# A change to a kernel

A Trainium2 kernel in raw Bass. Each change is traced through the code before it is run; then its result is given, and at the end why.

## The inputs

From the reference program:

~~~python
D_MODEL = 1024
BATCH = 1
SEQ = 512
DEPTH = 1
N_MIXERS = 2
HEAD_DIM = 64
MIX_WIDTH = 3 * D_MODEL // 4
MEM_WIDTH = D_MODEL - MIX_WIDTH
MEM_HEADS = 4
MEM_HEAD_DIM = MEM_WIDTH // MEM_HEADS
MEM_TOKENS = 256
RWKV_HEADS = MIX_WIDTH // HEAD_DIM
DECAY_LORA = 64
ICLR_LORA = 64
GATE_LORA = 128
RWKV_COLS = 3 * MIX_WIDTH + DECAY_LORA + ICLR_LORA + GATE_LORA
RWKV_IN = RWKV_COLS + MEM_WIDTH
DIFF_HEADS = MIX_WIDTH // (2 * HEAD_DIM)
DIFF_IN = 3 * MIX_WIDTH + MEM_WIDTH
D_FF = 4 * D_MODEL
N_RWKV_LAYERS = (DEPTH + N_MIXERS - 1) // N_MIXERS
N_DIFF_LAYERS = DEPTH // N_MIXERS
Q_BLOCK = 128
RMS_EPS = 1e-6
GN_EPS = 64e-5
GRID_W = 64
NA_HEADS = 8
NA_KH_MAX = 8
NA_KW = 16
NA_QCB = NA_KW
NA_SPAN = 2 * NA_KW
SW_HEADS = 8
SW_KV_HEADS = 2
SW_WINDOW = 128
SW_BLOCK = 128
T5_BUCKETS = 32
T5_MAX_DIST = 128
FFN_HIDDEN = -(-8 * D_MODEL // (3 * 256)) * 256
A_W = NA_HEADS * HEAD_DIM
B_QW = SW_HEADS * HEAD_DIM
B_KVW = SW_KV_HEADS * HEAD_DIM
IN_WIDTH = sum(IN_WIDTHS)
def setup_inputs(seed=0):
    out = dict(first_inputs(seed))
    for name, value in second_inputs(seed + 1).items():
        if name != "x":
            out[name + "_2"] = value
    return out
def setup_inputs(seed=0):
    import zlib
    import numpy as np
    out = dict(_drawn_inputs(seed))
    spreads = {}
    factors = {'mem_norm_g': 8.0,
     'mem_q_norm_g': 8.0,
     'mem_k_norm_g': 8.0,
     'rw_w2': 5.353,
     'rw_a0': 3.283,
     'rw_k_k': 2.709,
     'rw_lnx_b': 8.0,
     'norm_mix_2': 5.753,
     'q_norm_a_2': 8.0,
     'k_norm_a_2': 8.0,
     'rpb_a_2': 8.0,
     'q_norm_b_2': 8.0,
     'k_norm_b_2': 8.0,
     'sink_b_2': 8.0,
     't5_table_2': 8.0,
     'norm_ffn_2': 8.0}
    for name, (base, spread) in spreads.items():
        noise = np.random.default_rng([zlib.crc32(name.encode()), seed]).standard_normal(out[name].shape)
        drawn = base * np.exp(spread * noise) if base else spread * noise
        out[name] = jnp.asarray(drawn.astype(out[name].dtype))
    for name, factor in factors.items():
        out[name] = (out[name] * factor).astype(out[name].dtype)
    return out
~~~

## The kernel

This version passes the check below. Parts that the changes do not touch are left out, as marked.

~~~python
import itertools
import numpy as np
import concourse.bass as bass
from concourse import mybir
F = mybir.dt.float32
R = mybir.dt.float32r
ALU = mybir.AluOpType
ACT = mybir.ActivationFunctionType
AXX = mybir.AxisListType.X
T = 512
NP = 6
NC = 8
# ... lines 13 to 15 left out
SOFT_ROUNDS = 2
LEVELS = (1, 2, 4, 8, 16, 32)
DECAY = 0.6065306597126334
# ... lines 19 to 24 stand in the diff
          ("level", 64 * 5), ("first", 64), ("firstt", 64), ("same", 64), ("scan", 512), ("rmseps", 1), ("gneps", 1)]
VECS = [("gmem", 8), ("gmix", 8), ("gffn", 8), ("mu", 20), ("w0", 6), ("a0", 6), ("kk", 6),
        ("ka", 6), ("rk", 6), ("lng", 6), ("lnb", 6), ("gmix2", 8), ("gffn2", 8), ("mq", 1),
        ("mk", 1), ("qa", 1), ("ka2", 1), ("qb", 1), ("kb", 1), ("sink", 8)]
def offsets(table):
    at, out = 0, {}
    for name, n in table:
# ... lines 32 to 34 left out
C_AT, NCST = offsets(CONSTS)
V_AT, NVEC = offsets(VECS)
NDER = 20 + 6 + 3 + 12 + 8 + 80
A_SPAN, A_KIND = (0, 64, 192, 256), (0, 1, 1, 2)
def b_span(n):
    return max(0, n - 1), min(4, n + 2)
class Plan:
    def __init__(self):
        self.steps, self.totals, self.numbers = [], {}, {}
    def count(self, kind, *key):
        self.totals[kind] = self.totals.get(kind, 0) + 1
        self.numbers[(kind, *key)] = self.totals[kind]
    def step(self, kind, *key):
        self.steps.append((kind, *key))
        self.count(kind, *key)
class Slots:
    def __init__(self, n):
        self.held, self.last, self.i = [False] * n, [None] * n, 0
        self.at, self.before = {}, {}
    def take(self, user):
# ... lines 55 to 60 left out
        self.at[user], self.before[user] = k, self.last[k]
        self.last[k] = user
    def give(self, user):
        self.held[self.at[user]] = False
    def keep(self, k, user):
        assert not self.held[k]
        self.held[k] = True
        self.at[user], self.before[user] = k, self.last[k]
class Tile:
# ... lines 70 to 75 stand in the diff
def turns(*gens):
    gens = list(gens)
    while gens:
        for g in list(gens):
            try:
                yield next(g)
# ... lines 82 to 97 left out
    for _ in range(n):
# ... lines 99 to 115 left out
def couples(tile):
    for _ in tile:
        next(tile, None)
        yield 1.6
def spaced(gen, took):
    for _ in gen:
        yield took
def make_plan(units):
# ... lines 124 to 129 stand in the diff
    plan.TB = tmps = Slots(4)
    plan.TC = late = Slots(4)
    state = {"loads": 0, "splits": 0, "units": 0, "lo": "wlo", "ahead": 1, "held": None}
# ... lines 133 to 135 left out
        for f in now:
            f()
    def loads(n):
# ... lines 139 to 148 stand in the diff
            state["splits"] += 1
    def unit(name):
        u = state["units"]
        assert units[u][0] == name, (units[u][0], name)
        state["units"] += 1
        splits(u + state["ahead"])
# ... lines 155 to 165 left out
    def tile(kind, key, name, ver, ks, n=T, j0=0, keep=None, hold=None, js=None, last=True,
             own=False):
# ... lines 168 to 182 left out
        if kind in ("qm", "km", "qa", "ka", "qb", "kb"):
# ... lines 184 to 187 left out
        elif kind in ("wa", "gd", "slab"):
            ftmp.take(("shift", t))
        elif kind in ("ff1", "vb"):
# ... lines 191 to 207 left out
        if kind in ("wa", "gd", "slab"):
# ... lines 209 to 212 left out
        if kind in QUERIES:
# ... lines 214 to 217 left out
        elif kind in ("km", "ka", "kb"):
# ... lines 219 to 256 left out
    def around(g1, g2, mid):
        for _ in range(8):
            next(g1)
        next(mid)
        for _ in range(3):
            next(g2)
# ... lines 263 to 311 stand in the diff
            yield from itertools.islice(k, 5)
            run(mem_rows)
            yield from k
        for u in range(2):
            w = unit(("memv", u))
# ... lines 317 to 347 left out
        yield from pipeline([item(n) for n in range(8)])
# ... lines 349 to 369 left out
    def ahead(p):
        k = projection(p, 1)
        for _ in range(4):
# ... lines 373 to 400 left out
        for kind in ("nb", "vn", "kn"):
# ... lines 402 to 433 left out
    def tail(p):
# ... lines 435 to 445 left out
        count("Ulo", "mix", p)
# ... lines 447 to 450 left out
            yield from couples(tile("qm", (i,), ("rw", 20 + i), "x", range(8)))
    mem_rows = norm(("m",))
# ... lines 453 to 484 stand in the diff
    run(filler)
    run(mem_projections())
    flush()
    flush()
    state["lo"] = "wlo_pool"
    mem_att = mem_attention()
    mix_order = (0, 1, 2, 3, 4, 6, 7, 5)
    for p in range(NP - 1):
        gens = [itertools.chain(bonus(p), *((states(p - 1), tail(p - 1)) if p else ())), ahead(p + 1)]
        filler = turns(*gens)
        blend(inverse(p), filler, FILL_PAIR[p])
        run(filler)
    outs = [tile("res", ("gffn", i), ("wo", i), "mix", mix_order, js=mix_order, own=i == 2) for i in range(3)]
    def beside():
# ... lines 499 to 505 stand in the diff
    blend(itertools.chain(inverse(NP - 1), states(NP - 1, 0.6), spaced(tail(NP - 1), 1)), filler, FILL_LAST)
# ... lines 507 to 513 stand in the diff
        if ahead_of:
            around(gens.pop(0), gens.pop(0), ahead_of.pop())
        for g in gens:
            run(g)
    for c in range(4):
        tiles(tile("ff1", (c, i), ("f1", 8 * c + i), "gffn", range(8)) for i in range(8))
        for i in range(8):
            run(tile("res", ("gmix2" if c == 3 else None, i), ("f2", c, i), ("glu1", c), range(8)))
# ... lines 522 to 529 left out
        plan.unit_end[w] = ("va", u)
# ... lines 531 to 571 left out
        yield from pipeline([item(hp, j) for hp in range(4) for j in range(4)])
# ... lines 573 to 575 left out
    for kind in range(3):
# ... lines 577 to 602 left out
        run(tile("res", ("gffn2", i), ("wo2", i), "y2", range(8)))
# ... lines 604 to 608 left out
            run(tile("last" if c == 2 else "res", (None, i), ("fd", c, i), ("glu", c), range(n)))
# ... lines 610 to 613 left out
class Waits:
    def __init__(self, e):
        self.e, self.been = e, {}
    def wait_ge(self, sem, value):
        if self.been.get(sem.name, 0) < value:
            self.been[sem.name] = value
            self.e.wait_ge(sem, value)
# ... lines 621 to 634 left out
def block_program(nc, xT, memT, wts, vecs, cst, w2a2, g2, biasA, biasB, xN, memN, out, units):
    plan = make_plan(units)
    N = lambda *key: plan.numbers[key]
    tiles = plan.tiles
    top = [16512]
    def sb(name, shape, dt=F):
        n = 4
        for d in shape[1:]:
            n *= d
        t = nc.alloc_sbuf_tensor_at(name, list(shape), dt, offset=top[0])
        top[0] += (n + 31) // 32 * 32
        return t
    def sb_at(name, shape, dt, offset):
        return nc.alloc_sbuf_tensor_at(name, list(shape), dt, offset=offset)
    banks = [nc.alloc_psum_tensor(f"bank{i}", [128, 512], F) for i in range(8)]
    D, MB, OB = banks[0:2], banks[2:7], banks[7]
    odd = MB[4]
    C_AT_BYTES = top[0]
    C, V, VD = sb("C", [128, NCST]), sb("V", [128, NVEC]), sb("VD", [128, NDER])
    H_AT = top[0]
    Hhi1, Hlo = sb("Hhi", [128, 8, T], R), sb("Hlo", [128, 8, T], R)
    U_AT = (top[0], top[0] + 16384)
# ... lines 657 to 662 stand in the diff
    slab = [sb(f"slab{i}", [128, T]) for i in range(3)]
    WA, GD = sb("WA", [128, T]), sb("GD", [128, T])
# ... lines 665 to 670 stand in the diff
    PC3 = [sb(f"PC{i}", [128, NC]) for i in range(3)]
    mst = sb("mst", [128, 32])
    low = top[0]
    memX = sb("memX", [128, 8, 256])
    memHhi, memHlo = sb("memHhi", [128, 8, 256], R), sb("memHlo", [128, 8, 256], R)
    x0 = [sb(f"x0{i}", [128, T]) for i in range(4)]
    x_rows, mem_rows = sb_at("x_rows", [128, 4, 1024], F, U_AT[0]), sb_at("mem_rows", [128, 2, 1024], F, U_AT[1])
# ... lines 678 to 680 left out
    qm = sb_at("qm", [128, 2, T], F, U_AT[0] + 6 * 2048)
    mem_end = top[0]
    top[0] = low
    wide = lambda name: sb(name, [128, NC, 128])
    narrow = lambda name: sb(name, [128, NC, 64])
# ... lines 686 to 700 stand in the diff
    srm, pTm = (r_, k_, sg), (Pi, kn)
    X = sb_at("X", [128, 8, T], F, H_AT)
    top[0] = arena
    Hhi2 = sb("Hhi2", [128, 8, T], R)
# ... lines 705 to 725 left out
    def c(name, a=0, n=None):
        o, w = C_AT[name]
        return C[:, o + a:o + a + (w if n is None else n)]
# ... lines 729 to 739 left out
    def acts(ver):
        if ver == "mem":
            return memHhi, memHlo
        if ver in ("mix", "att", "gffn2") or ver[0] == "glu1":
            return Uhi, Ulo
        return (Hhi1 if ver == "x" else Hhi2), Hlo
# ... lines 746 to 752 stand in the diff
        "evict vm_out root_out spread_out sg_out ta_out bo_out xm_out sb_out na_out nb_out sk_out vn_out kn_out "
        "t1_out gv_out xt_out xu_out yu_out uw_out pd_out phi_out yo1_out st_out yo2_out tg_out "
        "ms_out mt_out va_act va_dve as_out at_out vbt_out "
        "setup zero gd dve wide xhi xrow mrow mhi hsq lora shift_a shift sgp tap cum kf0 exp pc kksq bt rk ar bb "
# ... lines 757 to 765 left out
        kind = user[0]
        if kind in ("rs", "hn", "kk", "tn"):
# ... lines 768 to 783 left out
        if kind in TWO:
# ... lines 785 to 793 left out
    def of_unit(u):
        kind, i = plan.unit_end[u]
        if kind == "vm":
            return S["vm"], i + 1
        if kind == "va":
            return S["va"], i + 1
        return S["tile"], tile_n[i]
# ... lines 801 to 807 left out
    def lo_of(u):
        kind = plan.numbers[("lo", u)]
        return S[kind], N(kind, u)
    def tensor_program(e):
# ... lines 812 to 818 left out
        def bank(*user):
            before = plan.M.before[user]
            if before is not None:
                w.wait_ge(*out_of(before))
            return MB[plan.M.at[user]]
        def written(ver, k):
            if ver == "mem":
                w.wait_ge(S["mlo"], N("mlo", "mem", k))
# ... lines 827 to 840 left out
        def weight_block(t, i):
            x = tiles[t]
            hi, lo = acts(x.ver)
            if i == 0:
# ... lines 845 to 851 stand in the diff
                    i == 0, last)
            if last:
                p.then_inc(S["tile"])
        def vm_block(u, m, unit):
            t = vm_tile + m
# ... lines 857 to 863 stand in the diff
                xh, xl = memHhi[:, k, 128 * m:128 * m + 128], memHlo[:, k, 128 * m:128 * m + 128]
                wh, wl = whi[:, 256 * i:256 * i + 256], wlo[:, 256 * i:256 * i + 256]
# ... lines 866 to 869 left out
            if m == 1:
                p.then_inc(S["vm"])
# ... lines 872 to 878 stand in the diff
                    k = 2 * u + i
                    written("gmix2", k)
                    xh, xl = (z[:, k, 128 * j:128 * j + 128] for z in (Hhi2, Hlo))
                    wh, wl = whi[:, 512 * i:512 * i + 512], wlo[:, 512 * i:512 * i + 512]
# ... lines 883 to 886 left out
        def root(kind, *key):
# ... lines 888 to 890 left out
            w.wait_ge(S["C"], 16)
# ... lines 892 to 908 left out
        def spread(sq, n, root_key, *user):
            b = bank(*user)
            w.wait_ge(S["wide"], N("root", *root_key))
# ... lines 912 to 919 left out
        def key_rows(p):
            spread(ftmp[plan.F.at["sq", p]], T, ("f", p), "kk", p).then_inc(S["kk"])
        def group_rows(p):
            spread(z2, T, ("t", p), "tn", p).then_inc(S["tn"])
        def decay(p):
            w.wait_ge(S["w2"], 16)
# ... lines 926 to 931 left out
        def bonus(p):
# ... lines 933 to 935 left out
            mm(OB[:], c("bd64"), ftmp[plan.F.at["sq", p]][:], True, True).then_inc(S["bo"])
# ... lines 937 to 1048 left out
        def transfers(p):
# ... lines 1050 to 1053 left out
            to_features("phi", p, 128, (part(GA[q], 64, 64), part(BR[q], 0, 128))).then_inc(S["phi"])
        def outputs_within(p):
# ... lines 1056 to 1060 left out
            to_features("yo1", p, 64, (part(GA[q], 0, 64), part(BR[q], 64, 64)),
                        (part(Vn[q], 0, 64), part(RK[q], 0, 64))).then_inc(S["yo1"])
# ... lines 1063 to 1067 left out
        def state_step(p, ch):
# ... lines 1069 to 1071 left out
            if ch == 1:
                if p:
                    w.wait_ge(S["st_out"], N("st", p - 1, NC - 2))
                w.wait_ge(S["bo_out"], min(p + 2, NP))
# ... lines 1076 to 1079 left out
        def outputs_before(p):
# ... lines 1081 to 1087 left out
            x.then_inc(S["yo2"])
        def gate_rows(p):
            w.wait_ge(S["g2"], 16)
# ... lines 1091 to 1179 left out
        steps = {"mm": weight_block, "vmm": vm_block, "va": va_block, "root": root, "rs": norm_rows,
# ... lines 1181 to 1197 left out
        return x0[plan.X0.at["raw", t]] if tiles[t].kind in ("qm", "km") else tmp_of(("raw", t))
# ... lines 1199 to 1204 left out
    def ftmp_free(w, user):
        before = plan.F.before[user]
        if before is None:
            return
        kind = before[0]
        if kind == "shift":
            w.wait_ge(S["shift"], N("shift", before[1]))
        else:
            w.wait_ge(S["bo"], N("bo", before[1]))
    def tmp_free(w, user):
        ring = next(r for r in (plan.X0, plan.TB, plan.TC) if user in r.at)
        before = ring.before[user]
# ... lines 1217 to 1246 left out
    own = {}
    def number(kind, key):
        own[kind] = own.get(kind, 0) + 1
# ... lines 1250 to 1259 left out
        if x.kind in ("qm", "km", "qa", "ka", "qb", "kb"):
            number("hsq", (s[1],))
        if x.kind in ("gate", "up", "both", "g", "ff1"):
# ... lines 1263 to 1283 left out
    def vector_program(e):
        w = Waits(e)
        turn = [0]
        def own(instruction):
            turn[0] += 1
            instruction.then_inc(S["dve"])
        def own_ready():
            w.wait_ge(S["dve"], turn[0])
        def setup():
            w.wait_ge(S["V"], 16)
# ... lines 1294 to 1302 left out
        def split(u):
            lo, n = lo_of(u)
# ... lines 1305 to 1311 stand in the diff
            w.wait_ge(S["xhi"], i + 1)
            x = x0[plan.X0.at["x", i]][:]
            e.scalar_tensor_tensor(Hlo[:, i, :], x, v("gmix", i), Hhi1[:, i, :].bitcast(F), ALU.mult,
                                   ALU.subtract).then_inc(S["Hlo"])
        def mem_token(i):
            w.wait_ge(S["mhi"], i + 1)
            e.scalar_tensor_tensor(memHlo[:, i, :], memX[:, i, :], v("gmem", i), memHhi[:, i, :].bitcast(F),
                                   ALU.mult, ALU.subtract).then_inc(S["mlo"])
        def root(kind, *key):
# ... lines 1321 to 1334 left out
            if kind == "h" and tiles[key[0]].kind in QUERIES:
                q = tiles[key[0]]
                e.reciprocal(roots[q.kind][:, q.key[0], :], x).then_inc(S["wide"])
# ... lines 1338 to 1340 left out
            wide = sq[:, 0:n].rearrange("p (j x) -> p j x", x=64)
# ... lines 1342 to 1345 left out
            p.then_inc(S["wide"])
# ... lines 1347 to 1351 left out
        def evict(t):
# ... lines 1353 to 1387 left out
            elif x.kind == "ff1":
# ... lines 1389 to 1396 left out
                e.tensor_tensor(Ulo[:, i, :], z[:], Uhi[:, i, :].bitcast(F), ALU.subtract).then_inc(S["Ulo"])
# ... lines 1398 to 1422 left out
            elif x.kind == "up":
# ... lines 1424 to 1428 left out
                e.tensor_tensor(Hlo[:, i, :], z[:], Hhi2[:, i, :].bitcast(F), ALU.subtract).then_inc(S["Hlo"])
# ... lines 1430 to 1434 left out
        def gained(ver, i):
            to, lo = (Uhi, Ulo) if ver == "gffn2" else (Hhi2, Hlo)
            hi, lo, x = to[:, i, :], lo[:, i, :], X[:, i, :]
            if ver == "gmix2":
                hi, lo, x = columns(hi), columns(lo), rows(x)
# ... lines 1440 to 1467 left out
        def operands(p):
            w.wait_ge(S["exp"], 2 * p + 1)
            if p >= 2:
                w.wait_ge(S["yo2"], p - 1)
# ... lines 1472 to 1487 left out
        def score_b(p):
# ... lines 1489 to 1491 left out
            if p >= 2:
                w.wait_ge(S["uw"], p - 1)
                w.wait_ge(S["phi"], p - 1)
                w.wait_ge(S["yo1"], p - 1)
# ... lines 1496 to 1503 left out
            for h, b in enumerate(two):
                masked(of_head(BR[q], h)[:, :, 64:128], b, 64, 128, "inclneg").then_inc(S["sb_out"])
        def score_k(p):
# ... lines 1507 to 1509 left out
            if p >= 2:
                w.wait_ge(S["yo1"], p - 1)
# ... lines 1512 to 1514 left out
            for h, b in enumerate(two):
                masked(of_head(RK[p % 2], h), b, 64, 128, "inclpos").then_inc(S["sk_out"])
# ... lines 1517 to 1536 left out
        def increments(p):
            w.wait_ge(S["pd"], p + 1)
            w.wait_ge(S["pc"], p + 1)
            if p:
                w.wait_ge(S["yo2"], p)
# ... lines 1542 to 1546 left out
        def transfers(p):
            w.wait_ge(S["phi"], p + 1)
# ... lines 1549 to 1556 left out
        def outputs_before(p):
            w.wait_ge(S["yo2"], p + 1)
            w.wait_ge(S["yo1_out"], 2 * p + 2)
            e.tensor_tensor(y2[:, 64:T], y2[:, 64:T], MB[plan.M.at["yo2", p]][:, 64:T],
                            ALU.add).then_inc(S["yo2_out"])
# ... lines 1562 to 1572 left out
        def mixed_low(p):
            w.wait_ge(S["mixhi"], p + 1)
            e.tensor_tensor(Ulo[:, p, :], y2, Uhi[:, p, :].bitcast(F), ALU.subtract).then_inc(S["Ulo"])
        def head_rows(t):
            x = tiles[t]
            n, i = x.n, x.key[0] if x.key else 0
            raw, b = head_raw(t)[:, 0:n], MB[plan.M.at["hn", t]][:, 0:n]
# ... lines 1580 to 1588 left out
        def mem_scores(n):
# ... lines 1590 to 1596 left out
            w.wait_ge(S["wide"], N("root", "h", query_tile["qm"][1]))
# ... lines 1598 to 1604 left out
        def mem_turn(n):
            w.wait_ge(S["mt"], n + 1)
            w.wait_ge(S["mv"], n - 1)
            if n < 2:
                w.wait_ge(S["bk"], NP)
                w.wait_ge(S["bt"], 2 * NP)
# ... lines 1611 to 1615 left out
        def scores(n):
            ab, hp, j = n // 16, n // 4 % 4, n % 4
            a, z = span(n)
            width = 128 * (z - a)
# ... lines 1620 to 1629 left out
            w.wait_ge(S["wide"], N("root", "h", query_tile[kind][hp]))
# ... lines 1631 to 1652 left out
        def turn_weights(n):
            a, z = span(n)
            width = 128 * (z - a)
            w.wait_ge(S["at"], n + 1)
            w.wait_ge(S["av"], n - 1)
            for i in range(n // 16 + 1):
                wide = 512 if n < 16 else width
                e.tensor_copy(pT[n % 2][:, width * i:width * i + wide],
                              MB[plan.M.at["at", n, i]][:, 0:wide]).then_inc(S["at_out"])
        def attended_lo(g):
            src, hi, lo = (OB, odd)[g % 2][:], Uhi[:, g, :], Ulo[:, g, :]
            if g >= 4:
                src, hi, lo = rows(src), columns(hi), columns(lo)
            w.wait_ge(S["uhi"], g + 1)
            e.tensor_tensor(lo, src, hi.bitcast(F), ALU.subtract).then_inc(S["Ulo"])
# ... lines 1668 to 1678 left out
        steps = {"split": split, "x": token, "mx": mem_token, "root": root, "rs": norm_rows, "evict": evict,
# ... lines 1680 to 1690 left out
    def va_parts(j):
        outs = [(va[j][:], 0, 128)]
        if j < 3:
            outs.append((vs[j][0:64, :], 64, 128))
        if j:
            outs.append((vs[j - 1][64:128, :], 0, 64))
        return outs
# ... lines 1698 to 1708 stand in the diff
            w.wait_ge(S[f"xin{i % 4}"], 16 * (i // 4 + 1))
            e.activation(Hhi1[:, i, :], x, ACT.Copy, scale=v("gmix", i)).then_inc(S["xhi"])
        def row_squares(name, j):
            if name == "x":
                w.wait_ge(S[f"xrows{j // 2}"], 16)
            else:
                w.wait_ge(S["memrows"], 16)
# ... lines 1716 to 1718 left out
        def mem_token(i):
            x = memX[:, i, :]
            w.wait_ge(S[f"mem{i // 4}"], 16)
            e.activation(memHhi[:, i, :], x, ACT.Copy, scale=v("gmem", i)).then_inc(S["mhi"])
        def root(kind, *key):
# ... lines 1724 to 1727 left out
            w.wait_ge(S["wide"], r - 2)
            if kind in ("x", "m"):
                w.wait_ge(S[kind + "row"], n // 128)
                one = row_sums[kind].unsqueeze(2).broadcast_to([128, n // 128, 2])
                e.activation(st8[(r - 1) % 2][:, 0:n // 64].rearrange("p (j x) -> p j x", x=2), one, ACT.Sqrt,
                             scale=1.0 / 1024, bias=c("rmseps")).then_inc(S["root_out"])
# ... lines 1734 to 1737 left out
            scale, bias = {"f": (64.0, None), "t": (1.0, c("gneps"))}.get(kind, (1.0, c("rmseps")))
            to = st8[(r - 1) % 2][:, 0:n // 64].unsqueeze(2)
            if bias is None:
                e.activation(to, one, ACT.Sqrt, scale=scale).then_inc(S["root_out"])
            else:
                e.activation(to, one, ACT.Sqrt, scale=scale, bias=bias).then_inc(S["root_out"])
        def evict(t):
            x = tiles[t]
# ... lines 1746 to 1751 stand in the diff
                w.wait_ge(S["setup"], 1)
                if x.kind == "slab" and x.key[0]:
                    p = x.key[0] - 1
# ... lines 1755 to 1761 left out
                e.activation(dst[:], z[:], ACT.Copy,
                             scale=omu[:, j:j + 1]).then_inc(S["shift_a"])
            elif x.kind in ("qm", "km", "qa", "ka", "qb", "kb"):
                tmp_free(w, ("hsq", t))
                e.activation(head_square(t)[:, 0:n], head_raw(t)[:, 0:n], ACT.Square,
                             scale=1.0).then_inc(S["hsq"])
            elif x.kind == "res":
                gained(*x.key)
            elif x.kind == "ff1":
                w.wait_ge(S["sqr"], N("ff1", t))
                e.copy(Uhi[:, x.key[1], :], tmp_of(("raw", t))[:]).then_inc(S["ffhi"])
            elif x.kind == "g":
                dst = gates[x.key[0]]
                e.activation(dst, dst, ACT.Tanh, scale=0.5).then_inc(S["gact"])
            elif x.kind == "both":
                w.wait_ge(S["gated"], N("both", t))
                e.activation(Hhi2[:, x.key[0], :], tmp_of(("raw", t))[:], ACT.Copy,
                             scale=0.5).then_inc(S["bothhi"])
            elif x.kind == "gate":
                tmp_free(w, ("sig", t))
                e.activation(tmp_of(("sig", t))[:], tmp_of(("raw", t))[:], ACT.Sigmoid,
                             scale=1.0).then_inc(S["gsig"])
            elif x.kind == "up":
                w.wait_ge(S["sig"], 2 * N("up", t))
                e.copy(Hhi2[:, x.key[1], :], tmp_of(("sig", t - 1))[:]).then_inc(S["uphi"])
        def shift(t):
# ... lines 1788 to 1791 left out
            if kind == "wa":
                e.activation(WA[0:64, :], WA[0:64, :], ACT.Tanh, scale=1.0).then_inc(S["lora"])
            else:
                e.activation(GD[:], GD[:], ACT.Tanh, scale=0.5).then_inc(S["lora"])
        def gained(ver, i):
            to = Uhi if ver == "gffn2" else Hhi2
            hi, x = to[:, i, :], X[:, i, :]
            turn = (lambda z: z)
            if ver == "gmix2":
                hi, x, turn = columns(hi), rows(x), columns
            e.activation(hi, x, ACT.Copy, scale=v(ver, i)).then_inc(S["act"])
# ... lines 1803 to 1805 left out
            else:
                to = accb
                if ver != "gffn":
                    w.wait_ge(S["spread_out"], N("spread", "rs", "n", {"gmix2": "gffn", "gffn2": "gmix2"}[ver]))
            e.activation(turn(to[:]), x, ACT.Square, scale=1.0).then_inc(S["resq"])
        def table(function):
            w.wait_ge(S["C"], 16)
            e.activation(spare[:], c("rmseps"), function, scale=1.0)
        def decay(p):
            table(ACT.Tanh)
            w.wait_ge(S["sg"], p + 1)
            w.wait_ge(S["setup"], 1)
            e.activation(sg[:], MB[plan.M.at["sg", p]][:], ACT.Tanh, scale=0.5,
                         bias=hw0[:, p:p + 1]).then_inc(S["sg_out"])
        def rate(p):
# ... lines 1821 to 1824 left out
            e.activation(ta[:], MB[plan.M.at["ta", p]][:], ACT.Tanh, scale=0.5,
                         bias=ha0[:, p:p + 1]).then_inc(S["ta_out"])
        def exponents(p):
# ... lines 1828 to 1832 left out
            e.activation(Pp[:, :, 1:65], stk(sg), ACT.Exp, scale=-DECAY).then_inc(S["exp"])
# ... lines 1834 to 1836 left out
            e.activation(Pi[:], sg[:], ACT.Exp, scale=DECAY).then_inc(S["exp"])
        def key_square(p):
            ftmp_free(w, ("sq", p))
            w.wait_ge(S["shift"], N("shift", slab_tile[p, 1]))
            e.activation(ftmp_of(("sq", p))[:], k_[:], ACT.Square, scale=v("kk", p)).then_inc(S["kksq"])
        def turned(kind, to, last, scale=1.0):
            def step(p):
                w.wait_ge(S[kind], p + 1)
                if p == 0:
                    mem_done(w)
                if p >= 2:
                    w.wait_ge(S[last], p - 1)
                e.activation(to(p % 2), stk(MB[plan.M.at[kind, p]]), ACT.Copy, scale=scale).then_inc(S[kind + "_out"])
            return step
        def by_heads(kind, to, n, last=None):
            def step(p, *l):
                w.wait_ge(S[kind], N(kind, p, *l))
                if last and p >= 2:
                    w.wait_ge(S[last], p - 1)
                if p == 0 and kind == "na":
                    mem_done(w)
                for h in range(2):
                    b = MB[plan.M.at[(kind, p, *l, h)]]
                    e.copy(of_head(to(p % 2), h)[:, :, n], blocks(b[:, 0:4 * (n.stop - n.start)],
                                                                   n.stop - n.start)).then_inc(S[kind + "_out"])
            return step
        def outputs_within(p):
            w.wait_ge(S["yo1"], p + 1)
            if p:
                w.wait_ge(S["Ulo"], N("Ulo", "mix", p - 1))
            for g in range(2):
                to = y2.rearrange("p (c g x) -> p c g x", g=2, x=64)[:, :, g, :]
                e.copy(to, blocks(MB[plan.M.at["yo1", p, g]][:, 0:256], 64)).then_inc(S["yo1_out"])
        def group_square(p):
            w.wait_ge(S["yo2_out"], p + 1)
            e.activation(z2, y2, ACT.Square, scale=1.0).then_inc(S["zsq"])
        def gate_rows(p):
            w.wait_ge(S["tg_out"], p + 1)
            e.copy(Uhi[:, p, :], y2).then_inc(S["mixhi"])
        def mem_scores(n):
            x = mst[:, 8 * (n % 4):8 * (n % 4) + 8]
            hp, j = divmod(n, 4)
            w.wait_ge(S["wide"], N("root", "h", query_tile["qm"][1]))
            w.wait_ge(S["mmax"], n + 1)
            w.wait_ge(S["mt"], n - 2)
            if n < 3:
                w.wait_ge(S["ar"], 2 * NP)
                w.wait_ge(S["rk"], N("kk", NP - 1))
                w.wait_ge(S["bt"], 2 * NP)
            for i in range(2):
                e.activation(srm[n % 3][:, 256 * i:256 * i + 256], MB[plan.M.at["ms", n, i]][:, 0:256], ACT.Exp,
                             scale=roots["qm"][:, hp, 2 * j + i:2 * j + i + 1], bias=x[:, 2 + i:3 + i], accum_out=x[:, 4 + i:5 + i]).then_inc(S["ms_out"])
# ... lines 1889 to 1895 left out
        def mem_values(hp):
            w.wait_ge(S["mv"], 4 * hp + 4)
            e.copy(Uhi[:, 6 + hp, :], MB[plan.M.at["mpv", hp]][:]).then_inc(S["memhi"])
        def vm_out():
            w.wait_ge(S["vm"], 2)
            w.wait_ge(S["wide"], N("root", "m"))
            for m in range(2):
                e.activation(vm[:, m, :], D[(vm_first + m) % 2][:, 0:256], ACT.Copy,
                             scale=rsn[:, m:m + 1]).then_inc(S["vm_out"])
        vm_first = next(i for i, x in enumerate(tiles) if x.kind == "vm")
        def head_rows(t):
            if tiles[t].kind != "kb":
                return
            raw = head_raw(t)
# ... lines 1910 to 1914 left out
        def scores(n):
            a, z = span(n)
            width = 128 * (z - a)
# ... lines 1918 to 1925 left out
        def weights(n):
            a, z = span(n)
            width = 128 * (z - a)
# ... lines 1929 to 1934 left out
        def attended_hi(g):
            src, hi = (OB, odd)[g % 2][:], Uhi[:, g, :]
            if g >= 4:
                src, hi = rows(src), columns(hi)
            w.wait_ge(S["av"], last_av[g])
            e.copy(hi, src).then_inc(S["uhi"])
        def va_out():
            w.wait_ge(S["va"], 4)
            w.wait_ge(S["wide"], N("root", "n", "gmix2"))
# ... lines 1944 to 1949 left out
        steps = {"split": split, "x": token, "row": row_squares, "mx": mem_token, "root": root, "evict": evict, "shift": shift, "sg": decay,
# ... lines 1951 to 1961 left out
    def pool_program(e):
        w = Waits(e)
        before = [None]
        def turn():
            if before[0]:
                w.wait_ge(*before[0])
        counts = {}
        def done(instruction, sem):
            counts[sem] = counts.get(sem, 0) + 1
            before[0] = (S[sem], counts[sem])
            instruction.then_inc(S[sem])
        def setup():
            turn()
            done(e.memset(Pp[:, :, 0:1], 1.0), "zero")
        def split(u):
# ... lines 1977 to 1983 stand in the diff
            x = tiles[t]
            if x.kind == "res" and x.key[0] is not None and x.key[1]:
                w.wait_ge(S["resq"], N("sqr", *x.key))
                turn()
                done(e.tensor_tensor(accb[:], accb[:], tmp_of(("sqr", *x.key))[:], ALU.add), "sq_add")
            elif x.kind == "gate":
                z, s = tmp_of(("raw", t)), tmp_of(("sig", t))
# ... lines 1991 to 2032 left out
            return e.tensor_tensor(t[:], t[:], bcast(c("same"), NC), ALU.add)
# ... lines 2034 to 2045 left out
            done(e.tensor_copy(stk(AR[p % 2][:, 0, :]), bcast(c("same"), NC)), "ai")
        steps = {"split": split, "shift": shift, "evict": evict, "sg": decay, "ta": rate,
# ... lines 2048 to 2050 left out
        for kind, *key in plan.steps:
            if kind in steps:
                steps[kind](*key)
# ... lines 2054 to 2063 stand in the diff
            e.dma_start(x0[plan.X0.at["x", i]][:], xT[i]).then_inc(S[f"xin{i % 4}"], 16)
        def rows_in(name, i):
            e.dma_start(x_rows[:, 2 * i:2 * i + 2, :],
                        xN[2 * i:2 * i + 2].rearrange("k p n -> p k n")).then_inc(S[f"xrows{i}"], 16)
# ... lines 2068 to 2079 stand in the diff
                e.dma_start(X[:, 4 * i:4 * i + 4, :],
                            xT[4 * i:4 * i + 4].rearrange("k p n -> p k n")).then_inc(S[f"X{i}"], 16)
        def bias_in(ab, hp, kind):
            if ab == 0:
                if hp:
                    last = 4 * (hp - 1) + A_KIND.index(kind) + (kind == 1)
                    w.wait_ge(S["as_out"], 2 * last + 2)
                e.dma_start(bA[:, kind, :, :], biasA[hp, kind]).then_inc(S[f"bias{kind}"], 16)
            else:
                last = 14 + hp if hp < 2 else 16 + 4 * (hp - 2) + 3
                w.wait_ge(S["as_out"], 2 * last + 2)
                e.dma_start(bB[hp % 2][:], biasB[hp]).then_inc(S[f"bias{hp % 2}"], 16)
        def output(i):
            t = last_tile[i]
# ... lines 2094 to 2100 stand in the diff
            if kind in steps:
                steps[kind](*key)
        e.wait_ge(S["out"], 16 * 8)
    with nc.Block() as block:
        @block.sync
        def _(e):
            sync_program(e)
        @block.gpsimd
        def _(e):
            pool_program(e)
        @block.scalar
        def _(e):
            scalar_program(e)
        @block.vector
        def _(e):
            vector_program(e)
        @block.tensor
        def _(e):
# ... lines 2119 to 2142 left out
    same = (p[:, None] // 64 == p[None, :] // 64).astype(np.float32)
# ... lines 2144 to 2167 left out
def kernel(**inputs):
# ... lines 2169 to 2177 left out
    def unit(name):
        kind = name[0]
# ... lines 2180 to 2197 left out
        if kind in ("ba", "bb"):
# ... lines 2199 to 2202 left out
        if kind in ("fg", "fu"):
            return tiles(a["w_gate_2" if kind == "fg" else "w_up_2"][0], name[1], k8)
        return tiles(a["w_down_2"][0], name[2], range(8 * name[1], min(22, 8 * name[1] + 8)))
    units = unit_list()
    wts = np.zeros((len(units), 128, 1024), f32)
# ... lines 2208 to 2224 left out
    for kind, (q0, k0) in enumerate(((0, 0), (16, 8), (48, 32))):
        qc, kc = q0 + col, k0 + np.arange(32)
        win = np.clip(qc - 8, 0, 48)
# ... lines 2228 to 2253 left out
~~~

## The check

Each version is built for the chip and then run in the instruction-level simulator with its race detector on. The run must end, and the outputs must be finite and agree with the reference within bounds. A version can fail by a data race, a semaphore race, a deadlock, NaN or inf, wrong values, a read of memory that it has not written, or a refusal by the build. The simulator fills memory that was never written with NaN and refuses most reads of bytes that still belong to an earlier tile.

## Change 1, to the kernel above

~~~diff
--- before.py
+++ after.py
@@ -19,6 +19,7 @@
 RMS_EPS = 1e-6
 GN_EPS = 64e-5
 NW = 3
+SINGLE = {3: 3, 29: 4}
 QUERIES = ("qm", "qa", "qb")
 CONSTS = [("bd64", 128), ("mean", 128), ("ident", 128), ("cent", 128),
           ("mneg", 64), ("mpos", 64), ("inclneg", 64), ("inclpos", 64),
@@ -70,6 +71,20 @@
     def __init__(self, kind, key, unit, ver, ks, n, j0, js):
         self.kind, self.key, self.unit, self.ver, self.ks, self.n = kind, key, unit, ver, list(ks), n
         self.cols = [(j0 + (i if js is None else js[i])) * 128 for i in range(len(self.ks))]
+class Sets:
+    def __init__(self, n, single):
+        self.at, self.before, self.nth = [], [], []
+        last, uses, turn = {}, {}, 0
+        for u in range(n):
+            if u in single:
+                k = single[u]
+            else:
+                k, turn = turn % NW, turn + 1
+            uses[k] = uses.get(k, 0) + 1
+            self.at.append(k)
+            self.before.append(last.get(k))
+            self.nth.append(uses[k])
+            last[k] = u
 def run(gen):
     for _ in gen:
         pass
@@ -124,6 +139,7 @@
     plan = Plan()
     step, count = plan.step, plan.count
     plan.units, plan.tiles, plan.unit_end = units, [], {}
+    plan.W = Sets(len(units), SINGLE)
     plan.M = M = Slots(5)
     plan.F = ftmp = Slots(2)
     plan.X0 = x0 = Slots(4)
@@ -139,10 +155,11 @@
         while state["loads"] < n:
             step("load", state["loads"])
             state["loads"] += 1
-    def splits(n):
+    def splits(n, more=True):
         while state["splits"] < min(n, len(units)):
             u = state["splits"]
-            loads(min(u + NW, len(units)))
+            if more:
+                loads(min(u + NW, len(units)))
             plan.numbers[("lo", u)] = state["lo"]
             step("split", u)
             count(state["lo"], u)
@@ -263,49 +280,53 @@
         run(mid)
         run(g1)
         run(g2)
+    def mem_token(i):
+        step("mx", i)
+        count("mlo", "mem", i)
     firsts = [tile(kind, key, ("rw", m), "x", range(8), own=kind == "slab")
               for kind, key, m in (("wa", (18,), 18), ("gd", (19,), 19), ("slab", (0, 1), 6), ("slab", (0, 0), 0))]
     first_norm = norm(("x",))
-    for i in range(8):
+    def token_in(i):
         x0.take(("x", i))
         step("xload", i)
-        if i < 3:
-            loads(i + 1)
-        if i in (5, 6):
-            step("rowload", "x", i - 5)
+    for i, n in enumerate((1, 3, 4, 4)):
+        token_in(i)
+        loads(n)
+    for i in range(8):
         step("x", i)
         count("Hlo", "x", i)
-        if i < 3:
-            splits(i + 1)
         x0.give(("x", i))
+        if i < 4:
+            token_in(i + 4)
+            splits((1, 3, 4, 4)[i], False)
+        if i == 3:
+            step("cload")
+            for j in range(2):
+                step("rowload", "x", j)
+            step("memload")
+            loads(6)
+            step("gateload")
         if i == 7:
-            step("cload")
             for j in range(4):
                 step("row", "x", j)
             next(first_norm)
-        for n, g in enumerate(firsts[0:3]):
-            for _ in range(i + 1 if i == n else i > n):
+        for g, n in zip(firsts, ((1, 0, 0, 0), (1, 2, 2, 0), (1, 1, 1, 0))[i] if i < 3 else (1, 1, 1, i < 7)):
+            for _ in range(n):
                 next(g)
-            if i == 7 and n == 0:
-                splits(4)
-    step("memload")
+    for i in range(4):
+        mem_token(i)
     splits(5)
-    for _ in range(4):
-        next(firsts[3])
     run(first_norm)
     state["held"] = held = []
     for n, g in enumerate(firsts):
         run(g)
         if n:
             shift(held[n - 1])
-        if n == 2:
+        if n == 1:
             splits(6)
     shift(held[3])
     state["held"] = None
     state["ahead"] = NW - 1
-    def mem_token(i):
-        step("mx", i)
-        count("mlo", "mem", i)
     def mem_projections():
         for i in range(2):
             k = tile("km", (i,), ("memk", i), "mem", range(8), n=256)
@@ -453,32 +474,30 @@
     def between():
         square(0)
         yield
+        mem_token(4)
+        mem_token(5)
+        yield
         run(rates(0))
+        yield
+        mem_token(6)
+        yield
+        mem_token(7)
+        yield
         decays(0)
-        yield
-        mem_token(0)
-        mem_token(1)
         yield
         step("exps", 0)
         step("kf", 0)
-        mem_token(2)
         yield
         bank("root", "f", 0)
-        mem_token(3)
         yield
         for j in range(2):
             step("row", "m", j)
+        yield
         next(mem_rows)
-        mem_token(4)
-        yield
-        mem_token(5)
         yield
         bank("kk", 0)
         yield
-        mem_token(6)
-        yield
         step("ops", 0)
-        mem_token(7)
         yield
     filler = between()
     weave(spaced(values_and_queries(), 1), filler, 1)
@@ -499,7 +518,7 @@
         yield from turns(itertools.chain(bonus(NP - 1), states(NP - 2), tail(NP - 2)), mem_att)
         step("Xload")
         for i, g in enumerate(outs):
-            state["ahead"] = min(NW - 1, NW - i)
+            state["ahead"] = (NW - 1, NW, NW - 1)[i]
             yield from spaced(itertools.islice(g, 7), 0.8)
         state["ahead"] = NW - 1
     filler = beside()
@@ -507,7 +526,7 @@
     run(filler)
     state["lo"] = "wlo"
     for i in range(8):
-        run(outs[i] if i < 3 else tile("res", ("gffn", i), ("wo", i), "mix", range(8)))
+        run(outs[i] if i < 3 else tile("res", ("gffn", i), ("wo", i), "mix", range(8), own=i == 3))
     ahead_of = [norm(("n", "gffn"))]
     def tiles(gens):
         gens = list(gens)
@@ -657,6 +676,7 @@
     Uhi, Ulo = sb("Uhi", [128, 8, T], R), sb("Ulo", [128, 8, T], R)
     Wraw = [sb(f"Wraw{i}", [128, 1024]) for i in range(NW)]
     Wsp = [(sb(f"Whi{i}", [128, 1024], R), sb(f"Wlo{i}", [128, 1024], R)) for i in range(NW)]
+    sets = plan.W
     spare = sb("spare", [128, 1])
     st8 = [sb(f"st8{i}", [128, 8])[:] for i in range(2)]
     arena = top[0]
@@ -665,6 +685,7 @@
     w2s, g2s = sb("w2s", [128, 768]), sb("g2s", [128, 768])
     RS = sb("RS", [128, T])
     ftmp = [sb(f"ftmp{i}", [128, T]) for i in range(2)]
+    rates_at = top[0]
     sg, Pi, ta, kf, kn = (sb(n, [128, T]) for n in ("sg", "Pi", "ta", "kf", "kn"))
     Pp = sb("Pp", [128, NC, 65])
     bonus3 = [sb(f"bonus{i}", [128, T]) for i in range(3)]
@@ -686,15 +707,23 @@
     y2, z2 = sb("y2", [128, T])[:], sb("z2", [128, T])[:]
     PD = narrow("PD")
     AR, BR, GA, RK, Yi, Vn, Kn = ([None, None] for _ in range(7))
+    ga_at, br_at, ar_at = {}, {}, {}
     for i in (1, 0):
+        ga_at[i] = top[0]
         GA[i], Yi[i], Vn[i], Kn[i] = wide(f"GA{i}"), narrow(f"Yi{i}"), narrow(f"Vn{i}"), narrow(f"Kn{i}")
         if i == 0:
             T1, AK = narrow("T1"), narrow("AK")
-        RK[i], BR[i] = narrow(f"RK{i}"), wide(f"BR{i}")
+        RK[i] = narrow(f"RK{i}")
+        br_at[i] = top[0]
+        BR[i] = wide(f"BR{i}")
         if i == 0:
             MT, Xi = narrow("MT"), narrow("Xi")
             assert top[0] >= mem_end, (top[0], mem_end)
+        ar_at[i] = top[0]
         AR[i] = sb(f"AR{i}", [128, 2, T])
+    for n, raw, hi, lo in ((3, ar_at[1], rates_at, rates_at + 4096), (4, ar_at[0], ga_at[0], br_at[0])):
+        Wraw.append(sb_at(f"Wraw{n}", [128, 1024], F, raw))
+        Wsp.append((sb_at(f"Whi{n}", [128, 1024], R, hi), sb_at(f"Wlo{n}", [128, 1024], R, lo)))
     km, vm = sb("km", [128, 2, 256]), sb("vm", [128, 2, 256])
     assert top[0] <= nc.sbuf_usable_end, top[0]
     r_, k_, v_ = slab
@@ -746,7 +775,7 @@
     def small(*root):
         return st8[N("root", *root) % 2]
     S = {n: nc.alloc_semaphore("s_" + n) for n in (
-        "V C w2 g2 mem0 mem1 memrows xrows0 xrows1 X0 X1 xin0 xin1 xin2 xin3 win0 win1 win2 bias0 bias1 bias2 out "
+        "V C w2 g2 mem0 mem1 memrows xrows0 xrows1 X0 X1 xin0 xin1 xin2 xin3 win0 win1 win2 win3 win4 bias0 bias1 bias2 out "
         "whi wlo wlo_pool Hlo Ulo mlo umem memhi mixhi ffhi bothhi uphi uhi "
         "tile vm root rs hn vbt sg ta kk bo xm sb na nb sk vn kn t1 gv xt xu yu uw pd phi yo1 st yo2 tn tg "
         "ms mt mv va as at av "
@@ -845,7 +874,7 @@
                 w.wait_ge(*lo_of(x.unit))
                 d_free(t)
             k, j, n = x.ks[i], x.cols[i], x.n
-            whi, wlo = Wsp[x.unit % NW]
+            whi, wlo = Wsp[sets.at[x.unit]]
             written(x.ver, k)
             last = i == len(x.ks) - 1
             p = mm3(bank_of(t)[:, 0:n], whi[:, j:j + 128], wlo[:, j:j + 128], hi[:, k, 0:n], lo[:, k, 0:n],
@@ -857,7 +886,7 @@
             if u == 0:
                 d_free(t)
             w.wait_ge(*lo_of(unit))
-            whi, wlo = Wsp[unit % NW]
+            whi, wlo = Wsp[sets.at[unit]]
             for i in range(4):
                 k = 4 * u + i
                 written("mem", k)
@@ -872,7 +901,7 @@
         vm_tile = next(i for i, x in enumerate(tiles) if x.kind == "vm")
         def va_block(u, unit):
             w.wait_ge(*lo_of(unit))
-            whi, wlo = Wsp[unit % NW]
+            whi, wlo = Wsp[sets.at[unit]]
             for j in range(4):
                 b = bank("va", j) if u == 0 else MB[plan.M.at["va", j]]
                 for i in range(2):
@@ -1305,7 +1334,7 @@
             if plan.numbers[("lo", u)] == "wlo":
                 w.wait_ge(S["whi"], u + 1)
                 width = units[u][1]
-                k = u % NW
+                k = sets.at[u]
                 e.tensor_tensor(Wsp[k][1][:, 0:width], Wraw[k][:, 0:width], Wsp[k][0][:, 0:width].bitcast(F),
                                 ALU.subtract).then_inc(S["wlo"])
         def token(i):
@@ -1698,11 +1727,15 @@
     def scalar_program(e):
         w = Waits(e)
         def split(u):
-            w.wait_ge(S[f"win{u % NW}"], 16 * (u // NW + 1))
-            if u >= NW:
-                w.wait_ge(*of_unit(u - NW))
+            k, before = sets.at[u], sets.before[u]
+            w.wait_ge(S[f"win{k}"], 16 * sets.nth[u])
+            if before is not None:
+                w.wait_ge(*of_unit(before))
+            if k == 4:
+                w.wait_ge(S["yo1"], NP - 1)
+                w.wait_ge(S["phi"], NP - 1)
             width = units[u][1]
-            e.copy(Wsp[u % NW][0][:, 0:width], Wraw[u % NW][:, 0:width]).then_inc(S["whi"])
+            e.copy(Wsp[k][0][:, 0:width], Wraw[k][:, 0:width]).then_inc(S["whi"])
         def token(i):
             x = x0[plan.X0.at["x", i]][:]
             w.wait_ge(S["V"], 16)
@@ -1746,6 +1779,8 @@
             n = x.n
             if x.kind in ("ga", "last", "vb") or x.kind == "res" and x.key[0] is None:
                 return
+            if x.kind == "wa":
+                table(ACT.Tanh)
             w.wait_ge(S["evict"], evict_n[t])
             if x.kind in ("wa", "gd", "slab"):
                 dst, z, j = shifted(t)
@@ -1977,7 +2012,7 @@
             if plan.numbers[("lo", u)] == "wlo_pool":
                 w.wait_ge(S["whi"], u + 1)
                 turn()
-                width, k = units[u][1], u % NW
+                width, k = units[u][1], sets.at[u]
                 done(e.tensor_tensor(Wsp[k][1][:, 0:width], Wraw[k][:, 0:width],
                                      Wsp[k][0][:, 0:width].bitcast(F), ALU.subtract), "wlo_pool")
         def evict(t):
@@ -2054,10 +2089,13 @@
     def sync_program(e):
         w = Waits(e)
         def load(u):
-            if u >= NW:
-                w.wait_ge(*lo_of(u - NW))
+            k, before = sets.at[u], sets.before[u]
+            if before is not None:
+                w.wait_ge(*lo_of(before))
+            if k == 4:
+                w.wait_ge(S["yo2"], NP - 1)
             width = units[u][1]
-            e.dma_start(Wraw[u % NW][:, 0:width], wts[u, :, 0:width]).then_inc(S[f"win{u % NW}"], 16)
+            e.dma_start(Wraw[k][:, 0:width], wts[u, :, 0:width]).then_inc(S[f"win{k}"], 16)
         def token(i):
             if i >= 4:
                 w.wait_ge(S["Hlo"], N("Hlo", "x", i - 4))
@@ -2068,12 +2106,13 @@
         def constants_in():
             e.dma_start(C[:], cst).then_inc(S["C"], 16)
         def mem_in():
+            for i in range(2):
+                e.dma_start(memX[:, 4 * i:4 * i + 4, :],
+                            memT[4 * i:4 * i + 4].rearrange("k p n -> p k n")).then_inc(S[f"mem{i}"], 16)
+        def gates_in():
             e.dma_start(w2s[:], w2a2).then_inc(S["w2"], 16)
             e.dma_start(g2s[:], g2).then_inc(S["g2"], 16)
             e.dma_start(mem_rows[:], memN.rearrange("k p n -> p k n")).then_inc(S["memrows"], 16)
-            for i in range(2):
-                e.dma_start(memX[:, 4 * i:4 * i + 4, :],
-                            memT[4 * i:4 * i + 4].rearrange("k p n -> p k n")).then_inc(S[f"mem{i}"], 16)
         def residual_in():
             w.wait_ge(S["tile"], tile_n[slab_tile[NP - 1, 2]])
             for i in range(2):
@@ -2094,7 +2133,8 @@
             w.wait_ge(S["evict"], evict_n[t])
             e.dma_start(out[i], X[:, i, :]).then_inc(S["out"], 16)
         last_tile = {x.key[1]: t for t, x in enumerate(tiles) if x.kind == "last"}
-        steps = {"load": load, "xload": token, "rowload": rows_in, "cload": constants_in, "memload": mem_in, "Xload": residual_in,
+        steps = {"load": load, "xload": token, "rowload": rows_in, "cload": constants_in, "memload": mem_in, "gateload": gates_in,
+                 "Xload": residual_in,
                  "bias": bias_in, "out": output}
         e.dma_start(V[:], vecs).then_inc(S["V"], 16)
         for kind, *key in plan.steps:
~~~

### Trace

1. The diff in order.
- `SINGLE = {3: 3, 29: 4}` and class `Sets` replace `u % NW` by a map from unit to weight set; `plan.W` holds it.
- `splits(n, more=True)` can skip its loads.
- The start is reordered: four tokens and units 0 to 3 are loaded first; `cload`, `rowload`, `memload` and `gateload` come at i == 3; `mem_token` 0 to 3 moves ahead of `splits(5)`.
- `between()` gets `mem_token` 4 to 7 in new places.
- `beside()` changes `ahead`; `own=i == 3` appears in the res loop.
- `rates_at`, `ga_at`, `br_at`, `ar_at` record offsets. `Wraw3`, `Whi3`, `Wlo3`, `Wraw4`, `Whi4`, `Wlo4` are placed over existing buffers.
- Semaphores `win3` and `win4` are new.
- TensorE, VectorE, ScalarE, Pool and sync use `sets.at`, `sets.before`, `sets.nth`.
- Set 4 gets waits on `yo1`, `phi` and `yo2`. `wa` calls `table(ACT.Tanh)`. `mem_in` is split into `mem_in` and `gates_in`.

2. `Sets`, by hand. Units 0, 1, 2 get sets 0, 1, 2. Unit 3 gets set 3, nth 1, before None. Unit 4 gets set 0, before 0, nth 2; unit 5 gets set 1, before 1. In the middle, unit 28 has turn 27, set 0. Unit 29 gets set 4, before None, nth 1. Unit 30 has turn 28, set 1. `win{k}` is awaited at `16 * nth`. A set's next load waits for `lo_of(before)`, which follows the raw reads by both the hi copy and the subtraction, so one load per win semaphore is in flight. That numbering closes.

3. The lo semaphore. `w.wait_ge(S["whi"], u + 1)` counts splits in unit order, and splits still run u = 0, 1, 2, and so on. Sets do not alter that count.

4. Byte sizes of the overlays. `sg, Pi, ta, kf` are each 512 * 4 = 2048 bytes, allocated consecutively from `rates_at`. `Whi3` covers sg and Pi, `Wlo3` at +4096 covers ta and kf. Each AR, GA and BR is 4096 bytes, so `Wraw3`, `Wraw4`, `Whi4` and `Wlo4` each fit exactly. They add no space.

5. What lies under `Wraw3` at `ar_at[1]`? The arena restarts with `top[0] = low`, and line 686 (`y2, z2`) directly follows `narrow`. From low:
- y2 0, z2 2048, PD 4096.
- i = 1: GA1 6144, Yi1 10240, Vn1 12288, Kn1 14336, RK1 16384, BR1 18432, AR1 22528 to 26624.

The earlier layout from the same `low`:
- memX 0 to 8192 (8 * 256 * 4).
- memHhi 8192 to 16384, memHlo 16384 to 24576.
- x0[0] 24576 to 26624, then x0[1] to x0[3] up to 32768.

Lines 678 to 680 come after x0 and cannot move it. All sizes are multiples of 32, so no padding shifts anything. `Wraw3` therefore covers memHlo k = 6, 7 in its first 2048 bytes and the whole of x0[0] in its last 2048.

6. Is x0[0] live when unit 3 is loaded? `for i, n in enumerate((1, 3, 4, 4)): token_in(i); loads(n)` gives the sync order xload 0, load 0, xload 1, load 1, load 2, xload 2, load 3, xload 3. No `give` precedes these four takes, so the four tokens hold all four x0 slots. One of them is x0[0], whichever way the left-out body of `take` chooses.

7. Does anything order load 3 against that token? `load(3)` has `before` None and k is 3, so neither wait is emitted. `token(i)` waits only for i >= 4. `e.dma_start(Wraw[3][:, 0:width], ...)` writes columns 512 to 1023 into x0[0] while the token's DMA writes the same bytes. Unit 3 feeds a `tile` with 8 ks and `cols` up to 7 * 128, so its width has to be 1024. The Trainium skill's DMA page says two DMAs through the same engine are not ordered, and that only the completion semaphore orders them. No wait stands between the two, so the writes race.

8. The readers too. ScalarE `token` reads x0[0] after `xin`, and VectorE reads it again for `Hlo`. Neither read is ordered with load 3's DMA, so even if the first write order were lucky, the token could be read with weight bytes in it. The finding does not depend on timing alone.

9. The reuse. `token_in(i + 4)` refills the slots after tokens 0 to 3. The refill of x0[0] waits only on `Hlo` and writes into the upper half of `Wraw3`. `split(3)` is issued at i == 2, and the xload has no wait on it. With slot 0 going to token 0, the refill by token 4 can destroy the weights before ScalarE copies them. That is a second conflict on the same bytes.

10. The lower half, memHlo 6 and 7. `mem_token(6)` and `(7)` run in `between()`, long after split 3 on VectorE's queue, which reads `Wraw3` for the lo part. ScalarE's copy is covered by `whi`, and VectorE's own read by `wlo`: TensorE waits for it before the slab (0, 0) tile, and VectorE waits for that tile before it evicts it, ahead of `between()`. This half closes.

11. `Whi3`/`Wlo3` over sg to kf. First writers are decay, rate, cumulate and `exps` of p = 0 in `between()`, after slab (0, 0) in the plan; `sg` waits on a decay matmul that TensorE issues after the slab's, and matmuls complete in order. The left-out lines of rate were not needed for the finding.

12. Set 4. It waits `yo2` >= NP - 1 = 5 before loading AR0, and `yo1`, `phi` >= 5 before the hi copy into GA0. Pair 4 uses index 0 and pair 5 index 1, so the last users of index 0 are awaited for these reads. The choice of index 0 is consistent here.

13. Start-up semaphores. `C` is loaded at i == 3, after `wa` starts; `table` waits `S["C"]` >= 16. Sync's xloads 4 to 7 wait on `Hlo`, which needs `V` and `xin`, not `C`, and the `wa` eviction comes with the eighth block. TensorE's first blocks need `Hlo` and the lo parts, so no cycle shows.

14. Weighing. The build has no new space or operand conflict in the printed lines. The start-up overlap is met first: load 3 and the token in x0[0] write the same 2048 bytes per partition with no semaphore between, on every schedule. Wrong values would follow from it, but the race detector should meet the unordered accesses first. The forecast is a data race.

Verdict before the run: it fails with a data race (chance of passing: 4 in 100).

### Result

The version failed with a data race.

~~~text
RaceCondition: Single-core race (core 0)
WRITE(Wraw3_126) without proper synchronization with prior op WRITE(x00_94) that updates s_xin0 to 16, but this WRITE only waited on s_xin0 >= 0. Both are SDMA packets (numbered per (queue, engine) ring, over the whole run, in the order their producers registered them): prior is packets on HWDGE queue of SP (qSPDynamicHW) engines 0,1,2,3,4,5,6,7,8,9,10,11,12,13,14,15 (#1 on engine 0); current is packets on HWDGE queue of SP (qSPDynamicHW) engines 0,1,2,3,4,5,6,7,8,9,10,11,12,13,14,15 (#7 on engine 0): same ring (engine 0), but no packet from #1 up to (not including) #7 carries DMB or WB, and a [cut]
Prior Instruction I-172 :  SP DMACopy out=[dt.float32@x00_94_set:[[512, 128], [1, 512]]] in=[dt.float32@in_xT_set:[[512, 128], [1, 512]]] queue=qSPDynamicHW mode=Copy oob_is_err=True cce_op=AluOpType.bypass single_packet=False ant_dge_precooked=True  update:S[s_xin0]+=16
Current Instruction I-178 :  SP DMACopy out=[dt.float32@Wraw3_126_set:[[1024, 128], [1, 1024]]] in=[dt.float32@in_wts_set+393216:[[1024, 128], [1, 1024]]] queue=qSPDynamicHW mode=Copy oob_is_err=True cce_op=AluOpType.bypass single_packet=False ant_dge_precooked=True  update:S[s_win3]+=16
~~~

## Trying a fix

Steps 5 to 7 found this. I-178 is load 3, writing Wraw3_126 and s_win3; I-172 is the xin0 token in x00_94. The message is cut after ring packets #1 and #7. A repair that moves the buffer needs bytes free throughout start-up, also from step 9's refill: AR0 begins at or after mem_end, by the printed assert.

~~~diff
--- before.py
+++ after.py
@@ -722,5 +722,5 @@
         ar_at[i] = top[0]
         AR[i] = sb(f"AR{i}", [128, 2, T])
-    for n, raw, hi, lo in ((3, ar_at[1], rates_at, rates_at + 4096), (4, ar_at[0], ga_at[0], br_at[0])):
+    for n, raw, hi, lo in ((3, ar_at[0], rates_at, rates_at + 4096), (4, ar_at[0], ga_at[0], br_at[0])):
         Wraw.append(sb_at(f"Wraw{n}", [128, 1024], F, raw))
         Wsp.append((sb_at(f"Whi{n}", [128, 1024], R, hi), sb_at(f"Wlo{n}", [128, 1024], R, lo)))
@@ -2079,4 +2079,6 @@
             w.wait_ge(S["sk"], p + 1)
             turn()
+            if p == 0:
+                w.wait_ge(S["wlo"], N("wlo", 3))
             done(e.tensor_copy(stk(AR[p % 2][:, 0, :]), bcast(c("same"), NC)), "ai")
         steps = {"split": split, "shift": shift, "evict": evict, "sg": decay, "ta": rate,
~~~

Wraw3 now lies past memX, memHlo and all x0 slots, so neither the first tokens nor their refills touch it. Pool's first AR0 write waits for wlo 4, which follows both raw reads; VectorE's write comes after its eviction of the slab (0, 0) tile, and it evicts only after waiting for that tile, which TensorE starts only after wlo 4. Wraw4 reuses the bytes only after yo2 reaches 5. No space is added. Left-out scratch uses of sg to kf, or of the later layout under set 4, could hide a second fault, yet a pass is likelier. Chance of passing: 77 in 100.

The patched version failed with a data race.

~~~text
RaceCondition: Single-core race (core 0)
WRITE(spare_65) without proper synchronization with prior op WRITE(spare_65) which is Activation instruction #18, but this WRITE is only synchronized with Activation instructions through #17.
Prior Instruction I-1216 : ACT Activation wait:S[s_C]>=16 out=[dt.float32@spare_65_set:[[1, 128], [1, 1]]] in=[dt.float32@C_49_set+1792:[[1794, 128], [1, 1]], 0, 1, 0] func=ActivationFunctionType.Sqrt 
Current Instruction I-1227 : ACT Activation out=[dt.float32@spare_65_set:[[1, 128], [1, 1]]] in=[dt.float32@C_49_set+1792:[[1794, 128], [1, 1]], 0, 1, 0] func=ActivationFunctionType.Tanh 
~~~

### A second try, on top of the first

The first fault is gone, and one that it hid now shows. I-1216 is the Sqrt call of table, Activation #18; I-1227 is the Tanh call that the change put into evict for wa. Both write spare, waiting only for C, which orders no ACT write. ACT is synchronized only through #17, likely the last row square, the Sqrt call then opening root x. A repair can put #18 before the Tanh call by a wait. The evict wait supplies it: mem_token 0 to 3 stand before wa's eviction in the plan, so VectorE waits for mhi 4, raised by ACT after #18, before it evicts wa. Moving table below that wait keeps the early Tanh and needs no semaphore. The next table call, likely decay's, follows slab evictions whose waits lie past split 5, so it is ordered too.

~~~diff
--- before.py
+++ after.py
@@ -1780,7 +1780,7 @@
             if x.kind in ("ga", "last", "vb") or x.kind == "res" and x.key[0] is None:
                 return
+            w.wait_ge(S["evict"], evict_n[t])
             if x.kind == "wa":
                 table(ACT.Tanh)
-            w.wait_ge(S["evict"], evict_n[t])
             if x.kind in ("wa", "gd", "slab"):
                 dst, z, j = shifted(t)
~~~

ACT's wait on the wa eviction now precedes the second write of spare, and VectorE reached that eviction only after mhi 4, which ACT raised past #18. The wait stood there already, so no cycle, count or byte is added. The order of later table calls is unchanged. What remains is a fault further on that the stopped run could not show, in the left-out buffers under set 3 or set 4; a pass is still likelier. Chance of passing: 77 in 100.

The patched version passed the check.

The run confirms that both races are gone under the check; the patched version was not run on a chip. The patch cures the overlap. Pool's wait for `wlo` is already implied by its wait for `sk`, which TensorE raises only after it has waited for `wlo` 4 for the slab (0, 0) tile. Try 2 says that the move "keeps the early Tanh". It keeps the call, but gives up issuing it before the eviction wait. Its root x and decay placements guess at left-out lines. It also says that both writes wait only for `C`; the message prints no wait on I-1227, because `Waits` leaves out a wait already made. In the printed lines `spare` is only written, so the order that try 2 adds satisfies the check and changes no output.

## Why change 1 failed

The rule comes from the message and the Trainium skill's page "DMA: Bandwidth & Descriptors": a DMA's write is ordered after an earlier DMA's write by a wait that follows the earlier one's full completion count, and sharing a ring does not order the two writes. Before the change, unit 3 used set 0, whose buffers overlap no `x0` slot, and its load waited for `lo_of(0)`.

A chip would be exposed too: the page says such writes are unordered, and token 0's readers are not ordered against load 3 either. Actual corruption was not run.

The second fault has its own rule. Two ScalarE writes of the same bytes need between them a wait that follows the first or an explicit drain, because the check takes no order for such writes from the engine's queue alone. Before the change, `evict` made no `table` call, so no Tanh write of `spare` stood there.

The trace in hindsight. The forecast was right. Step 5 decided it by laying out both uses of the bytes from `low`. Steps 6 and 7 added that all four `x0` slots are held and that `load(3)` waits for nothing. Step 9's second conflict, the refill of `x0[0]` over unread weights, is real in the failing code and absent from the patched version, where the bytes no longer overlap.

The race on `spare` was missed. Step 13 looked at the new `table` call only for its wait on `C` and did not ask what orders its write. Steps 11 and 12 rest partly on left-out lines; step 11 names only those of `rate`, and step 12 names none. The passing run shows no fault there, but does not test either step by itself.

To carry over. When a new buffer is placed by offset over an existing one, add up in bytes every earlier layout that shares the arena, and check that each write into either buffer is ordered after the other buffer's earlier accesses to those bytes. When a call is added, check its scratch write against the previous one too, even on the same engine.
